# A change to a kernel

A Trainium2 kernel in Tile for eight cores. Each change is traced through the code before it is run; then its result is given, and at the end why.

## The inputs

From the reference program:

~~~python
D_MODEL = 1024
BATCH = 1
SEQ = 2048
DEPTH = 1
D_MIX = D_MODEL
ATT_HEADS = 8
HEAD_DIM = 64
D_ATT = ATT_HEADS * HEAD_DIM
D_CONV = D_MIX - D_ATT
DILATED_PATTERNS = ((128, 1), (512, 4), (2048, 16))
ROPE_THETA = 500000.0
ROT_DIM = HEAD_DIM // 4
CONV_WIDTH = 31
N_MEM = 256
XATT_HEADS = 4
XATT_HEAD_DIM = D_MODEL // XATT_HEADS
D_FF = 4 * D_MODEL
D_IN = 3 * D_ATT + 2 * D_CONV
EPS = 1e-6
NEG_INF = -1e30
kernel_name = "hybrid_dilated_swa_conformer_encoder"
_drawn_inputs = setup_float32
def setup_float32(seed: int = 0) -> dict:
    key = jax.random.key(0)
    ks = jax.random.split(key, 20)
    f32 = jnp.float32
    def w(k, shape, fan_in):
        return jax.random.normal(k, shape, f32) * (fan_in ** -0.5)
    def gain(k, shape):
        return 1.0 + 0.02 * jax.random.normal(k, shape, f32)
    return {
        "x": jax.random.normal(ks[0], (BATCH, SEQ, D_MODEL), f32),
        "mem": jax.random.normal(ks[1], (BATCH, N_MEM, D_MODEL), f32),
        "norm_mix_g": gain(ks[2], (DEPTH, D_MODEL)),
        "w_in": w(ks[3], (DEPTH, D_MODEL, D_IN), D_MODEL),
        "conv_w": w(ks[4], (DEPTH, CONV_WIDTH, D_CONV), CONV_WIDTH),
        "conv_b": 0.02 * jax.random.normal(ks[5], (DEPTH, D_CONV), f32),
        "conv_ln_g": gain(ks[6], (DEPTH, D_CONV)),
        "conv_ln_b": 0.02 * jax.random.normal(ks[7], (DEPTH, D_CONV), f32),
        "w_out": w(ks[8], (DEPTH, D_MIX, D_MODEL), D_MIX),
        "norm_x_g": gain(ks[9], (DEPTH, D_MODEL)),
        "norm_mem_g": gain(ks[10], (DEPTH, D_MODEL)),
        "w_xq": w(ks[11], (DEPTH, D_MODEL, D_MODEL), D_MODEL),
        "w_xk": w(ks[12], (DEPTH, D_MODEL, D_MODEL), D_MODEL),
        "w_xv": w(ks[13], (DEPTH, D_MODEL, D_MODEL), D_MODEL),
        "w_xo": w(ks[14], (DEPTH, D_MODEL, D_MODEL), D_MODEL),
        "norm_mlp_g": gain(ks[15], (DEPTH, D_MODEL)),
        "w_up": w(ks[16], (DEPTH, D_MODEL, D_FF), D_MODEL),
        "w_down": w(ks[17], (DEPTH, D_FF, D_MODEL), D_FF),
        "norm_final_g": gain(ks[18], (D_MODEL,)),
    }
def setup_float32(seed=0):
    import zlib
    import numpy as np
    out = dict(_drawn_inputs(seed))
    spreads = {}
    factors = {'norm_mix_g': 5.658,
     'conv_b': 3.518,
     'conv_ln_g': 5.356,
     'conv_ln_b': 6.51,
     'norm_x_g': 8.0,
     'norm_mem_g': 8.0,
     'norm_mlp_g': 9.89,
     'norm_final_g': 8.463}
    for name, (base, spread) in spreads.items():
        noise = np.random.default_rng([zlib.crc32(name.encode()), seed]).standard_normal(out[name].shape)
        drawn = base * np.exp(spread * noise) if base else spread * noise
        out[name] = __import__('jax').numpy.asarray(drawn.astype(out[name].dtype))
    for name, factor in factors.items():
        out[name] = (out[name] * factor).astype(out[name].dtype)
    return out
def setup_inputs():
    return {k: jnp.asarray(v).astype(jnp.bfloat16) for k, v in setup_float32(0).items()}
~~~

## The kernel

This version passes the check below. Parts that the changes do not touch are left out, as marked.

~~~python
import math
import ml_dtypes
import numpy as np
import concourse.bass as bass
from concourse import mybir
from concourse.libnrt import PhysicalAddress
from concourse.replica_groups import get_dma_mask_from_physical, logical_to_physical_core_id
from concourse.kernels.custom_comms.mesh import tile_mesh_allgather_device, tile_mesh_alltoall_device
BF = mybir.dt.bfloat16
F32 = mybir.dt.float32
HF = mybir.dt.float16
AF = mybir.ActivationFunctionType
ALU = mybir.AluOpType
AX = mybir.AxisListType
G = [list(range(8))]
EPS = 1e-6
NEG = -1e30
ALL = ("core_a", "core_b", "hbm")
def input_shard_spec():
    return {
        "conv_w": (None, None, ALL),
        "conv_b": (None, ALL),
        "mem": (None, "hbm", None),
        "w_xq": (None, None, ("core_a", "core_b")),
        "w_xk": (None, None, ("core_a", "core_b")),
        "w_xv": (None, None, ("core_a", "core_b")),
        "w_xo": (None, ("core_a", "core_b"), None),
    }
def off_of(p):
    return 64 * (p // 64) + 2 * (p % 32) + (p % 64) // 32
def make_consts():
# ... lines 32 to 36 left out
    def band(rel):
        return np.where((rel >= 0) & (rel <= 128), 0.0, NEG)
    m1 = band(koff[None, :] - off[:, None])
    m2 = band(w[None, :] - p[:, None])
    m3 = np.where(np.abs(p[None, :] - p[:, None]) <= 64, 0.0, NEG)
    first, last = w[None, :] < 64, w[None, :] >= 192
    masks["m1"] = m1
    masks["m1F"] = np.where(first, NEG, m1)
    masks["m1L"] = np.where(last, NEG, m1)
    masks["m2"] = m2
    masks["m2F"] = np.where(first, NEG, m2)
    masks["m2L"] = np.where(last, NEG, m2)
    masks["m3"] = m3
    def dup(m, h, other=None):
        r = m[64 * h:64 * h + 64]
        return np.concatenate([r, r if other is None else other[64 * h:64 * h + 64]], 0)
    for h in range(2):
        masks[f"h1{h}"] = dup(m1, h)
        masks[f"h2{h}"] = dup(m2, h)
        masks[f"h3{h}"] = dup(m3, h)
    masks["h1F"] = dup(masks["m1F"], 0, m1)
    masks["h1L"] = dup(m1, 1, masks["m1L"])
    masks["h2F"] = dup(masks["m2F"], 0)
    masks["h2L"] = dup(masks["m2L"], 1)
    cols["ident"] = np.eye(128)
    cols["ident2"] = (p[:, None] % 64 == np.arange(64)[None, :]) * 1.0
    R = np.zeros((128, 128))
# ... lines 64 to 78 left out
    for gi, grp in enumerate((cols, masks)):
        at = 0
        for k, v in grp.items():
            pos[k] = (gi, at, v.shape[1])
            at += v.shape[1]
        arrs.append(np.concatenate(list(grp.values()), axis=1).astype(ml_dtypes.bfloat16))
    half = 8
    freqs = (500000.0 ** (-np.arange(0, 16, 2, dtype=np.float32) / 16)).astype(np.float32)
# ... lines 87 to 93 left out
def kernel(tc, ins, outs):
    nc = tc.nc
    PE, ACT, DVE, POOL, SP = nc.tensor, nc.scalar, nc.vector, nc.gpsimd, nc.sync
# ... lines 97 to 101 left out
    def bcast(ap, axis, n):
        a = ap.unsqueeze(axis)
        shp = list(a.shape)
        shp[axis] = n
        return a.to_broadcast(shp)
    with (
        tc.sbuf_pool(name="pers", bufs=1) as P,
        tc.sbuf_pool(name="wts", bufs=4) as WT,
        tc.psum_pool(name="ps", bufs=4) as PS,
        tc.manual_schedule(engines={mybir.EngineType.PE, mybir.EngineType.Activation, mybir.EngineType.Pool}),
    ):
        def ps_s(name="s", dt=F32, cols=512):
            return PS.tile([128, cols], dt, name=name, tag="s", bufs=4)
        def ps_o(name="o", dt=F32, cols=512):
            return PS.tile([128, cols], dt, name=name, tag="o", bufs=4)
        early_cm = tc.sbuf_pool(name="early", bufs=1)
        E = early_cm.__enter__()
        x_cm = tc.sbuf_pool(name="xpool", bufs=1)
        X = x_cm.__enter__()
        wz = P.tile([128, 512], BF, name="wz")
        DVE.memset(wz[:], 0.0)
        ones2 = P.tile([128, 128], BF, name="ones2")
# ... lines 124 to 126 left out
        win = X.tile([128, 5, 8, 64], BF, name="win")
        wsrc = ins["w_in"][0]
        order = [1, 0, 2, 4, 3]
        def load_win(j):
            ACT.dma_start(
                out=win[:, j],
                in_=wsrc[:, bass.ds(pid_a * 64 + 512 * j, 64)].rearrange("(k p) n -> p k n", p=128),
            )
        load_win(order[0])
        ACT.preload_act_table_set("natural_log_exp_and_others")
        def warm(n, cols=512):
            wp = ps_o("warm")
            for _ in range(n):
                PE.matmul(wp[:, 0:cols], lhsT=wz[:, 0:128], rhs=wz[:, 0:cols], start=True, stop=True)
        warm(20)
        gcol = P.tile([128, 5, 8], BF, name="gcol")
        def wtile(name):
            return WT.tile([128, 8, 1024], BF, name=name, tag="w", bufs=4)
# ... lines 145 to 147 left out
        def load_x(nb, e):
            SP.dma_start_transpose(out=xb[e][nb], in_=xv[e][nb * 256:(nb + 1) * 256, :])
# ... lines 150 to 154 left out
        C = [P.tile([128, c.shape[1]], BF, name=f"consts{i}") for i, c in enumerate(carr)]
# ... lines 156 to 158 left out
        def cc(key):
            g, a, n = cpos[key]
            return C[g][:, a:a + n]
        ident = cc("ident")
        ident2 = cc("ident2")
        identh = P.tile([128, 128], HF, name="identh")
        tabs = X.tile([128, 2, 1024], F32, name="tabs")
        POOL.memset(tabs[:, 0, :], 1.0)
        POOL.memset(tabs[:, 1, :], 0.0)
        vs = E.tile([128, 1280], HF, name="vs")
        kr = E.tile([128, 1280], HF, name="kr")
        U = E.tile([128, 1040], HF, name="U")
# ... lines 171 to 173 left out
        T34 = E.tile([128, 34], BF, name="T34")
# ... lines 175 to 178 left out
        cwr = E.tile([31, 128], BF, name="cwr")
        cb = E.tile([128, 1], BF, name="cb")
        lng = E.tile([128, 2, 8], BF, name="lng")
# ... lines 182 to 186 left out
        cbf = E.tile([128, 1], F32, name="cbf")
        POOL.tensor_copy(cbf[:], cb[:])
        SP.dma_start(out=C[1][:], in_=cdram[1][:, :])
        memT = E.tile([128, 8, 128], BF, name="memT")
        SP.dma_start_transpose(out=memT[:], in_=ins["mem"][0])
        wqT = E.tile([128, 2, 1024], BF, name="wqT")
        SP.dma_start_transpose(out=wqT[:], in_=ins["w_xq"][0])
        wkv = E.tile([128, 2, 8, 256], BF, name="wkv")
        for i, nm in enumerate(("w_xk", "w_xv")):
            SP.dma_start(out=wkv[:, i], in_=ins[nm][0].rearrange("(k p) n -> p k n", p=128))
        wxo = E.tile([128, 2, 1024], BF, name="wxo")
        SP.dma_start(out=wxo[:], in_=ins["w_xo"][0].rearrange("(k p) n -> p k n", p=128))
        gfin = P.tile([128, 1024], BF, name="gfin")
        gfq = P.tile([128, 256], BF, name="gfq")
        quad = P.tile([128, 128], F32, name="quad")
# ... lines 202 to 208 left out
        def load_wo(i):
            for e in range(2):
                SP.dma_start(
                    out=wo[i][64 * e:64 * e + 64],
                    in_=ins["w_out"][0][512 * i:512 * i + 512, :].rearrange("(r d) n -> d r n", d=64),
                )
        load_wo(1)
        def load_w(name, src, gate=None):
            t = wtile(name)
            v = src.rearrange("(k p) n -> p k n", p=128)
            for hh in range(2):
                if gate is not None and gate[hh] is not None:
                    hold(t[:, 4 * hh, 0:1], gate[hh])
                SP.dma_start(out=t[:, 4 * hh:4 * hh + 4, :], in_=v[:, 4 * hh:4 * hh + 4, :])
            return t
        def hold(dst, after):
            ACT.copy(dst, after[:, 0:1])
        epsc = P.tile([128, 4], F32, name="epsc")
# ... lines 227 to 230 left out
        def power(dst, ss, col):
            POOL.tensor_scalar(dst, ss, 1.0 / 1024, EPS, ALU.mult, ALU.add)
            POOL.tensor_tensor(dst, dst, epsc[:, col:col + 1].to_broadcast([128, dst.shape[1]]), op=ALU.pow)
        def scale_win(j):
            DVE.tensor_tensor(win[:, j].bitcast(HF), win[:, j], bcast(gcol[:, 0, :], 2, 64), op=ALU.mult)
        scale_win(order[0])
        rbc = X.tile([128, 1024], F32, name="rbc")
        sqp_cm = tc.sbuf_pool(name="sq", bufs=2)
        SQ = sqp_cm.__enter__()
        qs = X.tile([128, 1024], HF, name="qs")
        ks = X.tile([128, 1024], HF, name="ks")
        av = X.tile([128, 1024], HF, name="av")
        tg = X.tile([128, 1024], HF, name="tg")
        qr = E.tile([128, 1024], HF, name="qr")
        s2t = {}
        def squares(nb, es=(0, 1)):
            for e in es:
                sq = SQ.tile([128, 8, 256], HF, name="sq")
                ACT.activation(sq[:], xb[e][nb], AF.Square, scale=1.0 / 16)
                s4 = SQ.tile([128, 4, 256], HF, name="s4")
                DVE.tensor_tensor(s4[:], sq[:, 0:4, :], sq[:, 4:8, :], op=ALU.add)
                s2t[e, nb] = SQ.tile([128, 2, 256], HF, name="s2", tag="s2", bufs=4)
                DVE.tensor_tensor(s2t[e, nb][:], s4[:, 0:2, :], s4[:, 2:4, :], op=ALU.add)
        def proj(pt, j, nb):
            cs = slice(256 * (nb % 2), 256 * (nb % 2) + 256)
            for k in range(8):
                for e in range(2):
                    PE.matmul(
                        pt[64 * e:64 * e + 64, cs], lhsT=win[:, j, k, :].bitcast(HF), rhs=xb[e][nb][:, k, :],
                        start=(k == 0), stop=(k == 7), skip_group_check=True,
                    )
        def rms(hf):
# ... lines 263 to 272 left out
            lt = SQ.tile([128, 512], F32, name="lt", bufs=1)
            ACT.activation(lt[:], ssp[:], AF.Ln, scale=0.25, bias=epsc[:, 0:1])
            ACT.activation(rbc[:, hs], lt[:], AF.Exp, scale=-0.5)
        def evac_qk(hf, pj):
            hs = slice(512 * hf, 512 * hf + 512)
            DVE.tensor_tensor(ks[:, hs], pj[1][:], rbc[:, hs], op=ALU.mult)
            DVE.scalar_tensor_tensor(qs[:, hs], pj[0][:], 0.125, rbc[:, hs], ALU.mult, ALU.mult)
        def rope(hf, which=(0, 1)):
            hs = slice(512 * hf, 512 * hf + 512)
            for src, dst, o in [((ks, kr, 128), (qs, qr, 0))[w_] for w_ in which]:
                rp = ps_s("rp")
                PE.matmul(rp[:], lhsT=cc("rot"), rhs=src[:, hs], start=True, stop=True)
                t1 = SQ.tile([128, 512], F32, name="t1")
                POOL.tensor_tensor(t1[:], src[:, hs], tabs[:, 0, hs], op=ALU.mult)
                t2 = SQ.tile([128, 512], F32, name="t2", bufs=1)
                DVE.tensor_tensor(t2[:], rp[:], tabs[:, 1, hs], op=ALU.mult)
                DVE.tensor_tensor(dst[:, o + 512 * hf:o + 512 * hf + 512], t1[:], t2[:], op=ALU.add)
        def evac_g(hf, pj):
            hs = slice(512 * hf, 512 * hf + 512)
            DVE.scalar_tensor_tensor(tg[:, hs], pj[4][:], -1.0, rbc[:, hs], ALU.mult, ALU.mult)
            DVE.tensor_scalar(tg[:, hs], tg[:, hs], 80.0, None, ALU.min)
        def gate_g(hf):
            hs = slice(512 * hf, 512 * hf + 512)
            gl = SQ.tile([128, 512], F32, name="gl", bufs=1)
            ACT.activation(gl[:], tg[:, hs], AF.Exp)
            ACT.activation(gl[:], gl[:], AF.Ln, bias=epsc[:, 3:4])
            ACT.activation(tg[:, hs], gl[:], AF.Exp, scale=-1.0)
            DVE.tensor_tensor(U[:, 8 + 512 * hf:520 + 512 * hf], tg[:, hs], av[:, hs], op=ALU.mult)
        def evac_va(hf, pj):
            hs = slice(512 * hf, 512 * hf + 512)
            DVE.tensor_tensor(vs[:, 128 + 512 * hf:640 + 512 * hf], pj[2][:], rbc[:, hs], op=ALU.mult)
            DVE.tensor_tensor(av[:, hs], pj[3][:], rbc[:, hs], op=ALU.mult)
# ... lines 305 to 342 left out
        D = E.tile([128, 34, 64], BF, name="D")
# ... lines 344 to 356 left out
        rope(1, (1,))
        proj(pj1[3], 3, 3)
        D_cps = ps_o("cp")
        for s in range(5):
            PE.matmul(D_cps[:], lhsT=D[:, 2 * s:2 * s + 2, :].rearrange("p a b -> p (a b)"), rhs=U[:, s:s + 512], start=(s == 0), stop=False)
        evac_g(1, pj1)
        evac_va(1, pj1)
        gate_g(1)
        sqp_cm.__exit__(None, None, None)
        x_cm.__exit__(None, None, None)
        y_cm = tc.sbuf_pool(name="ypool", bufs=1, reuse_waits="tile")
        Y = y_cm.__enter__()
        qn = E.tile([128, 16, 2, 32], HF, name="qn")
        kn = E.tile([128, 18, 2, 32], HF, name="kn")
        vn = E.tile([128, 18, 2, 32], HF, name="vn")
        for t in (kn, vn):
            POOL.memset(t[0:64, 0], 0.0)
            POOL.memset(t[64:128, 17], 0.0)
        def blocks(dst, src):
            for e in range(2):
                for h in range(2):
                    rows, er = slice(64 * h, 64 * h + 64), slice(64 * e, 64 * e + 64)
                    o = 1 if h == 0 else 0
                    b0 = 0 if h == 0 else 15
                    POOL.tensor_copy(dst[rows, o:o + 17, e, :], src[er, 128 + 32 * b0:128 + 32 * b0 + 544].rearrange("p (b i) -> p b i", i=32))
        blocks(kn, kr)
        for e in range(2):
            for h in range(2):
                POOL.tensor_copy(qn[64 * h:64 * h + 64, :, e, :], qr[64 * e:64 * e + 64, 512 * h:512 * h + 512].rearrange("p (b i) -> p b i", i=32))
        blocks(vn, vs)
        qnf = qn[:].rearrange("p b e i -> p (b e i)")
        knf = kn[:].rearrange("p b e i -> p (b e i)")
        vnf = vn[:].rearrange("p b e i -> p (b e i)")
        junk_cm = tc.sbuf_pool(name="junk", bufs=2)
        J = junk_cm.__enter__()
        cy = Y.tile([128, 1024], HF, name="cy")
        V1 = E.tile([128, 17, 64], HF, name="V1")
        V2 = E.tile([128, 2, 5, 128], HF, name="V2")
        V3 = E.tile([128, 8, 128], HF, name="V3")
        msq = Y.tile([128, 8, 128], HF, name="msq")
        memg = Y.tile([128, 8, 128], F32, name="memg")
        memn = Y.tile([128, 8, 128], HF, name="memn")
        mrl = E.tile([128, 128], F32, name="mrl")
        kvT = Y.tile([128, 4, 128], HF, name="kvT")
        gmo = Y.tile([128, 1024], HF, name="gmo")
        mmo = Y.tile([128, 1024], HF, name="mmo")
        gm = WT.tile([128, 8, 8, 128], HF, name="gm", tag="w", bufs=4)
        mm_ = WT.tile([128, 8, 1024], HF, name="mm", tag="w", bufs=4)
        cr = P.tile([128, 8, 128], HF, name="cr")
        def fill_v3():
            vt = ps_o("vt", HF, 1024)
            for r8 in range(8):
                PE.transpose(vt[:, 128 * r8:128 * r8 + 128], vs[:, 128 + r8:128 + r8 + 8 * 127 + 1:8], identh)
            ACT.copy(V3[:].rearrange("p a b -> p (a b)"), vt[:])
        def fill_v2(r2):
            vt = ps_o("vt", HF, 1024)
            for j in range(5):
                st = 128 + 2 * (128 * j - 64) + r2
                PE.transpose(vt[:, 128 * j:128 * j + 128], vs[:, st:st + 255:2], identh)
            ACT.copy(V2[:, r2].rearrange("p a b -> p (a b)"), vt[:, 0:640])
        def fill_v1(h):
            vt = ps_o("vt", HF, 1024)
            js = list(range(0, 9)) if h == 0 else list(range(9, 17))
            for i, j in enumerate(js):
                kc = (2 * j - 16 * h) * 64
                PE.transpose(vt[:, 64 * i:64 * i + 64], vnf[64 * h:64 * h + 64, kc:kc + 128], identh[64 * h:64 * h + 64, 64 * h:64 * h + 64])
            ACT.copy(V1[:, js[0]:js[0] + len(js), :].rearrange("p a b -> p (a b)"), vt[:, 0:64 * len(js)])
        cps = {0: D_cps}
        def fill_conv(hf, s0, s1):
            if hf not in cps:
                cps[hf] = ps_o("cp")
            for s in range(s0, s1):
                o0 = 8 + 512 * hf + (s - 8)
                PE.matmul(cps[hf][:], lhsT=D[:, 2 * s:2 * s + 2, :].rearrange("p a b -> p (a b)"), rhs=U[:, o0:o0 + 512], start=(s == 0), stop=(s == 16))
            if s1 == 17:
                ACT.activation(cy[:, 512 * hf:512 * hf + 512], cps[hf][:], AF.Identity, bias=cbf[:])
        def prep_mem():
            ACT.activation(msq[:], memT[:], AF.Square, scale=1.0 / 16)
            POOL.tensor_tensor(memg[:], memT[:], bcast(gcol[:, 3, :], 2, 128), op=ALU.mult)
        def fill_ms():
            mp = ps_o("mp")
            for k in range(8):
                PE.matmul(mp[:, 0:128], lhsT=ones2[:], rhs=msq[:, k, :], start=(k == 0), stop=(k == 7))
            ACT.activation(mrl[:], mp[:, 0:128], AF.Ln, scale=0.25, bias=epsc[:, 0:1])
            ACT.activation(mrl[:], mrl[:], AF.Exp, scale=-0.5)
            POOL.tensor_tensor(memn[:], memg[:], bcast(mrl[:], 1, 8), op=ALU.mult)
        def fill_kv(i):
            if i == 0:
                cps["kv"] = ps_o("kp")
            kp = cps["kv"]
            for d in range(2):
                o = 256 * i + 128 * d
                for k in range(8):
                    PE.matmul(kp[:, o:o + 128], lhsT=wkv[:, i, k, 128 * d:128 * d + 128], rhs=memn[:, k, :], start=(k == 0), stop=(k == 7), skip_group_check=True)
            if i == 1:
                ACT.activation(kvT[:, 0:2].rearrange("p a b -> p (a b)"), kp[:, 0:256], AF.Copy, scale=1.0 / 16)
                ACT.copy(kvT[:, 2:4].rearrange("p a b -> p (a b)"), kp[:, 256:512])
        def fill_g(hf):
            gp = ps_o("gp")
            for k in range(4):
                for d in range(2):
                    kk = 4 * hf + k
                    PE.matmul(gp[:, 128 * k:128 * k + 128], lhsT=wqT[:, d, 128 * kk:128 * kk + 128], rhs=kvT[:, d, :], start=(d == 0), stop=(d == 1), skip_group_check=True)
            ACT.copy(gmo[:, 512 * hf:512 * hf + 512], gp[:])
        def fill_m(hf):
            mp = ps_o("mp2")
            for d in range(2):
                PE.matmul(mp[:], lhsT=kvT[:, 2 + d, :], rhs=wxo[:, d, 512 * hf:512 * hf + 512], start=(d == 0), stop=(d == 1))
            ACT.copy(mmo[:, 512 * hf:512 * hf + 512], mp[:])
        m1 = E.tile([128, 16], F32, name="m1")
        m2 = E.tile([128, 16], F32, name="m2")
        m3 = E.tile([128, 16], F32, name="m3")
        def rowmax(ps_ap, mask, mcol):
            n = mask.shape[1]
            jt = J.tile([128, 256], BF, name="jt")
            DVE.tensor_tensor_reduce(
                out=jt[:, 0:n], in0=ps_ap, in1=mask, scale=1.0, scalar=-3.0e38,
                op0=ALU.add, op1=ALU.max, accum_out=mcol,
            )
        def p3_cols(t, o, e, r8):
            return t[64 * e:64 * e + 64, o + r8:o + r8 + 8 * 127 + 1:8]
        def p2_cols(t, o, e, r2, a0, n):
            st = o + 2 * a0 + r2
            return t[64 * e:64 * e + 64, st:st + 2 * (n - 1) + 1:2]
        def max3(g3):
            sp = [ps_s("a3"), ps_s("a3")]
            for i in range(4):
                r8 = 4 * g3 + i
                for e in range(2):
                    PE.matmul(sp[e][:, 128 * i:128 * i + 128], lhsT=p3_cols(qr, 0, e, r8), rhs=p3_cols(kr, 128, e, r8), start=True, stop=True, skip_group_check=True)
            for e in range(2):
                for i in range(4):
                    r8 = 4 * g3 + i
                    rowmax(sp[e][:, 128 * i:128 * i + 128], cc("m3"), m3[:, 2 * r8 + e:2 * r8 + e + 1])
        def max2(r2, cp):
            sp = [ps_s("a2"), ps_s("a2")]
            for i in range(2):
                c = 2 * cp + i
                for e in range(2):
                    PE.matmul(sp[e][:, 256 * i:256 * i + 256], lhsT=p2_cols(qr, 0, e, r2, 128 * c, 128), rhs=p2_cols(kr, 128, e, r2, 128 * c - 64, 256), start=True, stop=True, skip_group_check=True)
            for e in range(2):
                for i in range(2):
                    c = 2 * cp + i
                    col = (2 * r2 + e) * 4 + c
                    mk = cc("m2F") if c == 0 else cc("m2L") if c == 3 else cc("m2")
                    rowmax(sp[e][:, 256 * i:256 * i + 256], mk, m2[:, col:col + 1])
        def max1(ip):
            sp = [ps_s("a1"), ps_s("a1")]
            for i in range(2):
                for h in range(2):
                    Tl = 2 * ip + i
                    kc = (2 * Tl) * 64
                    PE.matmul(sp[h][:, 256 * i:256 * i + 256], lhsT=qnf[64 * h:64 * h + 64, 128 * Tl:128 * Tl + 128], rhs=knf[64 * h:64 * h + 64, kc:kc + 256], start=True, stop=True, skip_group_check=True)
            for h in range(2):
                for i in range(2):
                    T = 8 * h + 2 * ip + i
                    mk = cc("m1F") if T == 0 else cc("m1L") if T == 15 else cc("m1")
                    rowmax(sp[h][:, 256 * i:256 * i + 256], mk, m1[:, T:T + 1])
        max3(0)
        max3(1)
        fill_conv(0, 5, 9)
        m3b = E.tile([128, 16], BF, name="m3b")
        DVE.tensor_copy(m3b[:], m3[:])
        A3 = Y.tile([128, 128], BF, name="A3")
        for b in range(2):
            POOL.tensor_tensor(
                A3[:, 64 * b:64 * b + 64].rearrange("p (e x i) -> p e x i", e=2, x=4),
                bcast(m3b[:].rearrange("p (i e) -> p e i", e=2), 2, 4),
                cc("s3")[:, 64 * b:64 * b + 64].rearrange("p (e x i) -> p e x i", e=2, x=4),
                op=ALU.mult,
            )
        prep_mem()
        xown = P.tile([128, 2, 1024], BF, name="xown")
        ACT.dma_start(out=xown[:], in_=x[bass.ds(pid_a * 256, 256), :].rearrange("(p e) d -> p e d", e=2))
        max2(0, 0)
        fill_ms()
        fill_conv(0, 9, 13)
        max2(0, 1)
        fill_conv(0, 13, 17)
        max2(1, 0)
        fill_conv(1, 0, 5)
        max2(1, 1)
        fill_conv(1, 5, 10)
        m2b = E.tile([128, 16], BF, name="m2b")
        DVE.tensor_copy(m2b[:], m2[:])
        A2 = Y.tile([128, 4, 128], BF, name="A2")
        for c in range(4):
            for b in range(2):
                POOL.tensor_tensor(
                    A2[:, c, 64 * b:64 * b + 64].rearrange("p (e x i) -> p e x i", e=2, x=16),
                    bcast(m2b[:].rearrange("p (i e c) -> p c e i", e=2, c=4)[:, c], 2, 16),
                    cc("s2")[:, 64 * b:64 * b + 64].rearrange("p (e x i) -> p e x i", e=2, x=16),
                    op=ALU.mult,
                )
        max1(0)
        fill_conv(1, 10, 14)
        max1(1)
        fill_conv(1, 14, 17)
        fill_kv(0)
        hold(wo[0][:, 0, 0:1], cy)
        load_wo(0)
        with nc.allow_non_contiguous_dma(reason="small gain vectors"):
            SP.dma_start(out=gcol[:, 2, :], in_=ins["norm_mlp_g"][0].rearrange("(k p) -> p k", p=128))
        for q in range(4):
            SP.dma_start(out=gfq[32 * q:32 * q + 32, :], in_=ins["norm_final_g"][256 * q:256 * q + 256].unsqueeze(0).to_broadcast([32, 256]))
        SP.dma_start(out=gfin[:], in_=ins["norm_final_g"][:].unsqueeze(0).to_broadcast([128, 1024]))
        tile_mesh_alltoall_device(tc, cr[:], cy[:].rearrange("p (s n) -> p s n", s=8), replica_groups=G)
        max1(2)
        fill_kv(1)
        fill_v3()
        max1(3)
        pm = ps_s("pm")
        PE.matmul(pm[:, 0:16], lhsT=A3[:], rhs=cc("b3"), start=True, stop=True, skip_group_check=True)
        for c in range(4):
            PE.matmul(pm[:, 16 + 4 * c:20 + 4 * c], lhsT=A2[:, c, :], rhs=cc("b2"), start=True, stop=True, skip_group_check=True)
        fill_v2(0)
        fill_v2(1)
        fill_v1(0)
        fill_v1(1)
        fill_g(0)
        fill_g(1)
        uc = Y.tile([128, 8, 128], HF, name="uc")
        usq = Y.tile([128, 8, 128], HF, name="usq")
        crs = E.tile([128, 128], F32, name="crs")
        z0 = Y.tile([128, 8, 128], HF, name="z0")
        zz = Y.tile([128, 8, 128], HF, name="zz")
        zc = Y.tile([128, 8, 128], HF, name="zc")
        zl = Y.tile([128, 8, 128], F32, name="zl")
        sg = Y.tile([128, 8, 128], HF, name="sg")
        cs_ = Y.tile([128, 8, 128], HF, name="cs")
        lnf = E.tile([128, 2, 8], F32, name="lnf")
        mu = E.tile([128, 128], HF, name="mu")
        crh = E.tile([128, 128], HF, name="crh")
        POOL.tensor_copy(lnf[:], lng[:])
        def ln_mean():
            mean = ps_s("mean")
            for r in range(8):
                PE.matmul(mean[:, 0:128], lhsT=cc("lnm"), rhs=cr[:, r, :], start=(r == 0), stop=(r == 7))
            ACT.copy(mu[:], mean[:, 0:128])
            POOL.tensor_tensor(uc[:], cr[:], bcast(mu[:], 1, 8), op=ALU.subtract)
        def ln_sq():
            DVE.scalar_tensor_tensor(usq[:], uc[:], 1.0 / 256, uc[:], ALU.mult, ALU.mult)
        def ln_var():
            var = ps_s("var")
            for r in range(8):
                PE.matmul(var[:, 0:128], lhsT=cc("lnm"), rhs=usq[:, r, :], start=(r == 0), stop=(r == 7))
            ACT.activation(crs[:], var[:, 0:128], AF.Ln, scale=256.0, bias=epsc[:, 0:1])
            ACT.activation(crh[:], crs[:], AF.Exp, scale=-0.5)
            for hh, eng in enumerate((DVE, POOL)):
                hs = slice(4 * hh, 4 * hh + 4)
                eng.tensor_tensor(z0[:, hs], uc[:, hs], bcast(crh[:], 1, 4), op=ALU.mult)
                for r in range(4 * hh, 4 * hh + 4):
                    eng.tensor_scalar(zz[:, r, :], z0[:, r, :], lnf[:, 0, r:r + 1], lnf[:, 1, r:r + 1], ALU.mult, ALU.add)
                eng.tensor_scalar(zc[:, hs], zz[:, hs], -80.0, None, ALU.max)
            gcc.wait_inc(gcc.sems[0], incs[0], acquire=[gma])
            gcc.wait_inc(gcc.sems[1], incs[1], acquire=[mm_[:]])
            gcm.__exit__(None, None, None)
        def ln_s(hh, step):
            hs = slice(4 * hh, 4 * hh + 4)
            if step == 0:
                ACT.activation(zl[:, hs], zc[:, hs], AF.Exp, scale=-1.0)
            elif step == 1:
                ACT.activation(zl[:, hs], zl[:, hs], AF.Ln, bias=epsc[:, 3:4])
            else:
                ACT.activation(sg[:, hs], zl[:, hs], AF.Exp, scale=-1.0)
                DVE.tensor_tensor(cs_[:, hs], sg[:, hs], zz[:, hs], op=ALU.mult)
        m1b = E.tile([128, 16], BF, name="m1b")
        pmx = E.tile([128, 16], F32, name="pmx")
        DVE.tensor_copy(pmx[:], pm[:, 0:16])
        mm = E.tile([128, 16], F32, name="mm")
        DVE.tensor_tensor(mm[:], pmx[:], pm[:, 16:32], op=ALU.max)
        DVE.tensor_copy(m1b[:], m1[:])
        M1b = E.tile([128, 16], BF, name="M1b")
        DVE.tensor_tensor(M1b[:], m1b[:], mm[:], op=ALU.max)
        ln_mean()
        B3 = Y.tile([128, 16, 8], BF, name="B3")
        DVE.tensor_tensor(B3[:], bcast(M1b[:], 2, 8), bcast(cc("u3"), 1, 16), op=ALU.mult)
        B2 = Y.tile([128, 16, 32], BF, name="B2")
        DVE.tensor_tensor(B2[:], bcast(M1b[:], 2, 32), bcast(cc("u2"), 1, 16), op=ALU.mult)
        pm2 = ps_s("pm2")
        M32 = E.tile([128, 48], F32, name="M32")
        for h in range(2):
            for e in range(2):
                PE.matmul(pm2[64 * e:64 * e + 64, 8 * h:8 * h + 8], lhsT=B3[:, 8 * h:8 * h + 8, :].rearrange("p a b -> p (a b)"), rhs=cc("c3")[:, e:16:2], start=True, stop=True, skip_group_check=True)
        for c in range(4):
            for h in range(2):
                for e in range(2):
                    o = 16 + (2 * c + h) * 2
                    PE.matmul(pm2[64 * e:64 * e + 64, o:o + 2], lhsT=B2[:, 4 * c + 2 * h:4 * c + 2 * h + 2, :].rearrange("p a b -> p (a b)"), rhs=cc("c2")[:, e:4:2], start=True, stop=True, skip_group_check=True)
        for b in range(2):
            for z in range(2):
                PE.matmul(pm2[64 * z:64 * z + 64, 32 + 8 * b:40 + 8 * b], lhsT=ident[:, 64 * b:64 * b + 64], rhs=M1b[:, 8 * z:8 * z + 8], start=True, stop=True, skip_group_check=True)
        DVE.tensor_copy(M32[:], pm2[:, 0:48])
        gma = gm[:].rearrange("p r k n -> p r (k n)")
        gcm = tc.collective(replica_groups=G, shared_outs=[gma, mm_[:]], sems=2)
        gcc = gcm.__enter__()
        incs = [gcc.remote_dma_broadcast_einops(gma, gmo[:], remote_sem=gcc.sems[0], repeat="R P F -> S P R F")]
        warm(2)
        num, den = [], []
        def open_sums():
            fill_m(0)
            fill_m(1)
            incs.append(gcc.remote_dma_broadcast_einops(mm_[:], mmo[:], remote_sem=gcc.sems[1], repeat="R P F -> S P R F"))
            for lst, nm in ((num, "num"), (den, "den")):
                lst.extend([ps_o(nm), ps_o(nm)])
        wflip = [0]
        def wprep(masks, mcols):
            wt = J.tile([128, 2, 256], BF, name="wt", tag="wt", bufs=10)
            for h in range(2):
                n = masks[h].shape[1]
                eng = DVE
                wflip[0] += 1
                eng.tensor_scalar(wt[:, h, 0:n], masks[h], M32[:, mcols[h]:mcols[h] + 1], None, ALU.subtract)
            return wt
        def mask_add(sp, o, wt, ko):
            for h in range(2):
                for z in range(2):
                    zr = slice(64 * z, 64 * z + 64)
                    PE.matmul(sp[z][:, o + 64 * h:o + 64 * h + 64], lhsT=wt[zr, h, ko:ko + 128], rhs=ident2[zr], start=False, stop=True, skip_group_check=True)
        def pv(e, bank, cols, V, rhs, st):
            PE.matmul(num[bank][64 * e:64 * e + 64, cols], lhsT=V, rhs=rhs, start=st, stop=True, skip_group_check=True)
        def dv(e, bank, cols, rhs, st):
            PE.matmul(den[bank][64 * e:64 * e + 64, cols], lhsT=ones, rhs=rhs, start=st, stop=True, skip_group_check=True)
        def exps(sp):
            ptile = []
            for z in range(2):
                pt = J.tile([128, 512], HF, name="pt", tag="pt", bufs=6)
                ACT.activation(pt[:], sp[z][:], AF.Exp)
                ptile.append(pt)
            return ptile
        def stage3(g3):
            sp = [ps_s("b3"), ps_s("b3")]
            ws = {}
            for i in range(4):
                r8 = 4 * g3 + i
                ws[i] = wprep([cc("h30"), cc("h31")], [r8, 8 + r8])
            for i in range(4):
                r8 = 4 * g3 + i
                for e in range(2):
                    PE.matmul(sp[e][:, 128 * i:128 * i + 128], lhsT=p3_cols(kr, 128, e, r8), rhs=p3_cols(qr, 0, e, r8), start=(i == 0), stop=False, skip_group_check=True)
            for i in range(4):
                mask_add(sp, 128 * i, ws[i], 0)
            return exps(sp)
        def out3(g3, pt):
            for i in range(4):
                r8 = 4 * g3 + i
                for bk in range(2):
                    cols = slice(r8, r8 + 8 * 63 + 1, 8)
                    for e in range(2):
                        pv(e, bk, cols, V3[:, r8, 64 * e:64 * e + 64], pt[e][:, 128 * i + 64 * bk:128 * i + 64 * bk + 64], r8 == 0)
                    for e in range(2):
                        dv(e, bk, cols, pt[e][:, 128 * i + 64 * bk:128 * i + 64 * bk + 64], r8 == 0)
# ... lines 709 to 724 left out
        def out2(r2, cp, pt):
            for i in range(2):
                c = 2 * cp + i
                st = 256 * (c % 2) + r2
                cols = slice(st, st + 255, 2)
                for jj in range(2):
                    o = 256 * i + 128 * jj
                    for e in range(2):
                        pv(e, c // 2, cols, V2[:, r2, c + jj, 64 * e:64 * e + 64], pt[e][:, o:o + 128], False)
                    for e in range(2):
                        dv(e, c // 2, cols, pt[e][:, o:o + 128], False)
# ... lines 736 to 752 left out
        def out1(ip, pt):
            for h in range(2):
                for i in range(2):
                    Tl = 2 * ip + i
                    cols = slice(64 * Tl, 64 * Tl + 64)
                    T = 8 * h + Tl
# ... lines 759 to 771 left out
        att = Y.tile([128, 1024], HF, name="att")
        def normalise():
            lts = [J.tile([128, 512], F32, name="dl", tag="dl", bufs=2) for _ in range(2)]
            for bk in range(2):
                ACT.activation(lts[bk][:], den[bk][:], AF.Ln)
                for q in range(2):
                    qs_ = slice(256 * q, 256 * q + 256)
                    ACT.activation(lts[bk][:, qs_], lts[bk][:, qs_], AF.Exp, scale=-1.0)
                    o = 512 * bk + 256 * q
                    DVE.tensor_tensor(att[:, o:o + 256], num[bk][:, qs_], lts[bk][:, qs_], op=ALU.mult)
            return lts[1]
        prev = None
        for ji, (st, ou, args) in enumerate(jobs):
            pt = st(*args)
            if prev is not None:
                prev[0](*prev[1], prev[2])
            if ji in steps:
                for fn in steps[ji]:
                    fn()
            prev = (ou, args, pt)
        prev[0](*prev[1], prev[2])
        lt_last = normalise()
        ln_s(1, 1)
        ln_s(1, 2)
        ar = P.tile([128, 8, 128], HF, name="ar")
        wup = [load_w(f"wup{i}", ins["w_up"][0][:, 1024 * i:1024 * i + 1024], gate=(lt_last, None) if i == 0 else None) for i in range(4)]
        tile_mesh_alltoall_device(tc, ar[:], att[:].rearrange("p (s n) -> p s n", s=8), replica_groups=G)
        hp = [[ps_s("hp"), ps_s("hp")] for _ in range(2)]
        h1 = P.tile([128, 2, 1024], HF, name="h1")
        def h1_out(nh):
            for e in range(2):
                (DVE.tensor_copy if e == 0 else ACT.copy)(h1[:, e, 512 * nh:512 * nh + 512], hp[e][nh][:])
        def out_mm(src, w, nh, rs_, last):
            for r in rs_:
                for e in range(2):
                    PE.matmul(
                        hp[e][nh][:], lhsT=src[64 * e:64 * e + 64, r, :], rhs=w[64 * e:64 * e + 64, r, 512 * nh:512 * nh + 512],
                        start=False, stop=(last and r == 7), skip_group_check=True,
                    )
        for nh in range(2):
            for e in range(2):
                PE.matmul(hp[e][nh][:], lhsT=ident, rhs=xown[:, e, 512 * nh:512 * nh + 512], start=True, stop=False, skip_group_check=True)
        for hh in range(2):
            for nh in range(2):
                out_mm(cs_, wo[1], nh, range(4 * hh, 4 * hh + 4), False)
        junk_cm.__exit__(None, None, None)
        y_cm.__exit__(None, None, None)
        early_cm.__exit__(None, None, None)
        late_cm = tc.sbuf_pool(name="late", bufs=2)
        L = late_cm.__enter__()
        gcf = P.tile([128, 8], F32, name="gcf")
        POOL.tensor_copy(gcf[:], gcol[:, 2, :])
        q4 = L.tile([128, 32], F32, name="q4", bufs=1)
        POOL.tensor_tensor(q4[:], ident[:, 0:32], ident[:, 32:64], op=ALU.add)
        POOL.tensor_tensor(q4[:], q4[:], ident[:, 64:96], op=ALU.add)
        POOL.tensor_tensor(q4[:], q4[:], ident[:, 96:128], op=ALU.add)
        for q in range(4):
            POOL.tensor_copy(quad[:, 32 * q:32 * q + 32], q4[:])
        def trans_pe(h, e, half):
            tp = ps_o("tp", HF, 1024)
            for k in range(4):
                kk = 4 * half + k
                PE.transpose(tp[:, 128 * k:128 * k + 128], h[:, e, 128 * kk:128 * kk + 128], identh)
            return tp
        def trans_x(e, half):
            tp = trans_pe(h1, e, half)
            DVE.tensor_tensor(hT[e][:, 4 * half:4 * half + 4, :], tp[:, 0:512].rearrange("p (k n) -> p k n", k=4), bcast(gcol[:, 1, 4 * half:4 * half + 4], 2, 128), op=ALU.mult)
        def trans(h, e, half, hT):
            tp = trans_pe(h, e, half)
            DVE.tensor_tensor(hT[:, 4 * half:4 * half + 3, :], tp[:, 0:384].rearrange("p (k n) -> p k n", k=3), bcast(gcol[:, 2, 4 * half:4 * half + 3], 2, 128), op=ALU.mult)
            for k in range(3, 4):
                kk = 4 * half + k
                ACT.activation(hT[:, kk, :], tp[:, 128 * k:128 * k + 128], AF.Copy, scale=gcf[:, kk:kk + 1])
        def row_scale(h, e, col):
            jk = L.tile([128, 1024], BF, name="jk", bufs=2)
            ss = L.tile([128, 1], F32, name="ss", bufs=6)
            rs = L.tile([128, 1], F32, name="rs", bufs=6)
            ACT.activation(jk[:], h[:, e, :], AF.Square, accum_out=ss[:])
            power(rs[:], ss[:], col)
            return rs
        ss1 = [L.tile([128, 2], F32, name="ss1") for _ in range(2)]
        def h1_squares(nh):
            for e in range(2):
                jk = L.tile([128, 1024], BF, name="jk", bufs=2)
                ACT.activation(jk[:, 0:512], h1[:, e, 512 * nh:512 * nh + 512], AF.Square, accum_out=ss1[e][:, nh:nh + 1])
                if nh == 1:
                    rs1[e] = L.tile([128, 1], F32, name="rs", bufs=6)
                    POOL.tensor_tensor(ss1[e][:, 0:1], ss1[e][:, 0:1], ss1[e][:, 1:2], op=ALU.add)
                    power(rs1[e][:], ss1[e][:, 0:1], 1)
        hT = [L.tile([128, 8, 128], HF, name="hT") for _ in range(2)]
        rs1 = [None, None]
        pr = [L.tile([128, 4, 256], HF, name="pr") for _ in range(2)]
        pn = [L.tile([128, 4, 256], HF, name="pn") for _ in range(2)]
        nm = [L.tile([128, 4], F32, name="nm") for _ in range(2)]
        dn = [L.tile([128, 4], F32, name="dn") for _ in range(2)]
        rd = [L.tile([128, 4], F32, name="rd") for _ in range(2)]
        h2 = L.tile([128, 2, 1024], HF, name="h2", bufs=1)
        scs = {}
        def x_g(e, half, hh):
            if half == 0:
                scs[e, hh] = ps_s("sc")
            for k in range(4 * half, 4 * half + 4):
                PE.matmul(scs[e, hh][:].rearrange("p (r n) -> p r n", r=4), lhsT=hT[e][:, k, :], rhs=gm[:, 4 * hh:4 * hh + 4, k, :], start=(k == 0), stop=(k == 7), skip_group_check=True)
        def x_s(e, hh):
            sc = scs[e, hh]
            hc = slice(2 * hh, 2 * hh + 2)
            DVE.reduce_max(nm[e][:, hc], sc[:].rearrange("p (a b) -> p a b", a=2), axis=AX.X)
            DVE.tensor_scalar(nm[e][:, hc], nm[e][:, hc], rs1[e][:], -1.0, ALU.mult, ALU.mult)
            for i in range(2):
                hd = 2 * hh + i
                ACT.activation(pr[e][:, hd, :], sc[:, 256 * i:256 * i + 256], AF.Exp, bias=nm[e][:, hd:hd + 1], scale=rs1[e][:], accum_out=dn[e][:, hd:hd + 1])
            DVE.reciprocal(rd[e][:, hc], dn[e][:, hc])
            for i in range(2):
                hd = 2 * hh + i
                DVE.tensor_scalar(pn[e][:, hd, :], pr[e][:, hd, :], rd[e][:, hd:hd + 1], None, ALU.mult)
        pT = [L.tile([128, 8, 128], HF, name="pT") for _ in range(2)]
        tps = {}
        def x_t(e, hh):
            if hh == 0:
                tps[e] = ps_o("ptp", HF, 1024)
            for hd in (2 * hh, 2 * hh + 1):
                for t in range(2):
                    o = 256 * hd + 128 * t
                    PE.transpose(tps[e][:, o:o + 128], pn[e][:, hd, 128 * t:128 * t + 128], identh)
            (ACT.copy if hh else DVE.tensor_copy)(pT[e][:, 4 * hh:4 * hh + 4, :].rearrange("p a b -> p (a b)"), tps[e][:, 512 * hh:512 * hh + 512])
        def x_o(e, nh):
            xp = ps_s("xp")
            for k in range(8):
                PE.matmul(xp[:], lhsT=pT[e][:, k, :], rhs=mm_[:, k, 512 * nh:512 * nh + 512], start=(k == 0), stop=(k == 7))
            DVE.tensor_tensor(h2[:, e, 512 * nh:512 * nh + 512], xp[:], h1[:, e, 512 * nh:512 * nh + 512], op=ALU.add)
        warm(3)
        out_mm(ar, wo[0], 0, range(8), True)
        h1_out(0)
        h1_squares(0)
        out_mm(ar, wo[0], 1, range(4), True)
        trans_x(0, 0)
        out_mm(ar, wo[0], 1, range(4, 8), True)
        h1_out(1)
        h1_squares(1)
        trans_x(1, 0)
        x_g(0, 0, 0)
        trans_x(0, 1)
        x_g(0, 0, 1)
        trans_x(1, 1)
        x_g(0, 1, 0)
        x_s(0, 0)
        x_g(0, 1, 1)
        x_s(0, 1)
        x_g(1, 0, 0)
        x_g(1, 0, 1)
        x_t(0, 0)
        x_g(1, 1, 0)
        x_s(1, 0)
        x_t(0, 1)
        x_g(1, 1, 1)
        x_s(1, 1)
        x_o(0, 0)
        x_t(1, 0)
        x_o(0, 1)
        x_t(1, 1)
        mT = [L.tile([128, 8, 128], HF, name="mT") for _ in range(2)]
        trans(h2, 0, 0, mT[0])
        x_o(1, 0)
        trans(h2, 0, 1, mT[0])
        x_o(1, 1)
        rs2 = [None, None]
        rs2[0] = row_scale(h2, 0, 2)
        wdn = [load_w(f"wdn{i}", ins["w_down"][0][1024 * i:1024 * i + 1024, :]) for i in range(4)]
        hid = [L.tile([128, 32, 128], BF, name=f"hid{e}", bufs=1) for e in range(2)]
        def mlp_up(fc, e, only):
            for hf in (only,):
                up = ps_s("up")
                for ff in range(4):
                    f = 4 * hf + ff
                    for k in range(8):
                        PE.matmul(up[:, 128 * ff:128 * ff + 128], lhsT=wup[fc][:, k, 128 * f:128 * f + 128], rhs=mT[e][:, k, :], start=(k == 0), stop=(k == 7), skip_group_check=True)
                rl = L.tile([128, 512], BF, name="rl", bufs=3)
                ACT.activation(rl[:], up[:], AF.Relu)
                f0 = 8 * fc + 4 * hf
                DVE.tensor_tensor(hid[e][:, f0:f0 + 4, :].rearrange("p a b -> p (a b)"), up[:], rl[:], op=ALU.mult)
        mlp_up(0, 0, 0)
        trans(h2, 1, 0, mT[1])
        trans(h2, 1, 1, mT[1])
        mlp_up(0, 0, 1)
        rs2[1] = row_scale(h2, 1, 2)
# ... lines 957 to 961 left out
        ga0 = L.tile([128, 8, 1024], BF, name="ga0", bufs=1)
        gac = [L.tile([128, 8, 256], BF, name=f"gac{c}", bufs=1) for c in range(4)]
        def gather0(ci, dst_tile, ob, dst_rows):
            for arm in tc.SwitchCoreId([mybir.EngineType.Pool, mybir.EngineType.SP], n=128):
# ... lines 966 to 969 left out
                cc_.remote_dma(
                    dst_tile[:, me, :], ob[:], remote_sem=cc_.sems[ci], pid=root.pnc, routing_id=arm.pa.rid,
                    dma_engine_mask=masks_[me],
                )
                if me == 0:
                    cc_.wait_inc(cc_.sems[ci], sum(bin(m).count("1") for m in masks_), acquire=[dst_tile[:]])
                    for o_, i_ in dst_rows(dst_tile):
                        SP.dma_start(out=o_, in_=i_)
        h2s = L.tile([128, 4, 256], HF, name="h2s", bufs=1)
        rs2s = L.tile([128, 4], F32, name="rs2s", bufs=1)
        with nc.allow_non_contiguous_dma(reason="row scales"):
            for q in range(4):
                for c in range(4):
                    SP.dma_start(out=h2s[32 * q:32 * q + 32, c, :], in_=h2[32 * c:32 * c + 32, 1, 256 * q:256 * q + 256])
                    SP.dma_start(out=rs2s[32 * q:32 * q + 32, c:c + 1], in_=rs2[1][32 * c:32 * c + 32, :])
        cc_cm = tc.collective(replica_groups=G, shared_outs=[ga0[:]] + [g[:] for g in gac], sems=5)
        cc_ = cc_cm.__enter__()
        ov = out.rearrange("(r p e) d -> e p r d", r=8, e=2)
        h3 = L.tile([128, 1024], F32, name="h3", bufs=1)
# ... lines 989 to 994 left out
        jk = L.tile([128, 1024], BF, name="jk", bufs=2)
        ss = L.tile([128, 1], F32, name="ss", bufs=6)
        rs = L.tile([128, 1], F32, name="rs", bufs=6)
        ACT.activation(jk[:], h3[:], AF.Square, accum_out=ss[:])
        power(rs[:], ss[:], 1)
        ob = L.tile([128, 1024], BF, name="ob", bufs=1)
        DVE.scalar_tensor_tensor(ob[:], h3[:], rs[:], gfin[:], ALU.mult, ALU.mult)
        gather0(0, ga0, ob, lambda t: [(ov[0], t[:])])
        def down_chunk(c, dc, fs):
            for f in fs:
                for q in range(4):
                    PE.matmul(
                        dc[32 * q:32 * q + 32, 0:256], lhsT=hid[1][:, f, 32 * c:32 * c + 32], rhs=wdn[f // 8][:, f % 8, 256 * q:256 * q + 256],
                        start=(f == 0), stop=(f == 31), skip_group_check=True,
                    )
        def chunk_h3(c, dc):
            h3c = L.tile([128, 256], F32, name="h3c", bufs=2)
            DVE.scalar_tensor_tensor(h3c[:], dc[:, 0:256], rs2s[:, c:c + 1], h2s[:, c, :], ALU.mult, ALU.add)
            jc = L.tile([128, 256], BF, name="jc", bufs=2)
            sc_ = L.tile([128, 1], F32, name="sc_", bufs=2)
            ACT.activation(jc[:], h3c[:], AF.Square, accum_out=sc_[:])
            return h3c, sc_
        def chunk_out(c, h3c, sc_):
            sp_ = ps_s("ssum")
            PE.matmul(sp_[:, 0:1], lhsT=quad[:], rhs=sc_[:], start=True, stop=True)
            rc = L.tile([128, 2], F32, name="rc", bufs=2)
            ACT.activation(rc[:, 0:1], sp_[:, 0:1], AF.Ln, scale=1.0 / 1024, bias=epsc[:, 0:1])
            ACT.activation(rc[:, 1:2], rc[:, 0:1], AF.Exp, scale=-0.5)
            oc = L.tile([128, 256], BF, name="oc", bufs=4)
            DVE.scalar_tensor_tensor(oc[:], h3c[:], rc[:, 1:2], gfq[:], ALU.mult, ALU.mult)
            gather0(1 + c, gac[c], oc, lambda t, c=c: [(ov[1][32 * c:32 * c + 32, :, 256 * q:256 * q + 256], t[32 * q:32 * q + 32]) for q in range(4)])
# ... lines 1026 to 1033 left out
        chunk_out(*done)
        cc_cm.__exit__(None, None, None)
        late_cm.__exit__(None, None, None)
~~~

## The check

Each version is built for the chip and then run in the instruction-level simulator with its race detector on. The run must end, and the outputs must be finite and agree with the reference within bounds. A version can fail by a data race, a semaphore race, a deadlock, NaN or inf, wrong values, a read of memory that it has not written, or a refusal by the build. The simulator fills memory that was never written with NaN and refuses most reads of bytes that still belong to an earlier tile. Tile gives a tile its slot at its first write; tiles of one tag take their slots in the order in which the code first writes them, while other ready work may be reordered; a deadlock over slots is found when the kernel is built. The race detector takes semaphore waits and drains, with what follows from them, as order. Queue order serves between TensorE's matmuls and transposes, except in the row-tile case below; on another engine it does not order a compute instruction's write after an earlier compute instruction's read, whatever the distance. It also counts as data races, when nothing orders them, two engines on one PSUM bank and 32-partition quadrant, reads included; two matmuls from different row tiles of one tiling mode into one bank and quadrant; and two Pool instructions in which different Q7 cores both read or both write the same 16 partitions, the cores being counted from each operand's start partition. A wait on an engine's compute instruction covers its earlier compute instructions. Most reads of SBUF or PSUM bytes last written under another tensor's name are refused, padding included.

## Change 1, to the kernel above

~~~diff
--- before.py
+++ after.py
@@ -399,9 +399,9 @@
         mrl = E.tile([128, 128], F32, name="mrl")
         kvT = Y.tile([128, 4, 128], HF, name="kvT")
         gmo = Y.tile([128, 1024], HF, name="gmo")
-        mmo = Y.tile([128, 1024], HF, name="mmo")
+        mmo = P.tile([128, 1024], HF, name="mmo")
         gm = WT.tile([128, 8, 8, 128], HF, name="gm", tag="w", bufs=4)
-        mm_ = WT.tile([128, 8, 1024], HF, name="mm", tag="w", bufs=4)
+        mm_ = P.tile([128, 8, 1024], HF, name="mm")
         cr = P.tile([128, 8, 128], HF, name="cr")
         def fill_v3():
             vt = ps_o("vt", HF, 1024)
@@ -564,11 +564,15 @@
         max1(2)
         fill_kv(1)
         fill_v3()
-        max1(3)
         pm = ps_s("pm")
         PE.matmul(pm[:, 0:16], lhsT=A3[:], rhs=cc("b3"), start=True, stop=True, skip_group_check=True)
         for c in range(4):
             PE.matmul(pm[:, 16 + 4 * c:20 + 4 * c], lhsT=A2[:, c, :], rhs=cc("b2"), start=True, stop=True, skip_group_check=True)
+        pmx = E.tile([128, 16], F32, name="pmx")
+        DVE.tensor_copy(pmx[:], pm[:, 0:16])
+        mm = E.tile([128, 16], F32, name="mm")
+        DVE.tensor_tensor(mm[:], pmx[:], pm[:, 16:32], op=ALU.max)
+        max1(3)
         fill_v2(0)
         fill_v2(1)
         fill_v1(0)
@@ -578,11 +582,11 @@
         uc = Y.tile([128, 8, 128], HF, name="uc")
         usq = Y.tile([128, 8, 128], HF, name="usq")
         crs = E.tile([128, 128], F32, name="crs")
-        z0 = Y.tile([128, 8, 128], HF, name="z0")
+        z0 = usq
         zz = Y.tile([128, 8, 128], HF, name="zz")
         zc = Y.tile([128, 8, 128], HF, name="zc")
         zl = Y.tile([128, 8, 128], F32, name="zl")
-        sg = Y.tile([128, 8, 128], HF, name="sg")
+        sg = usq
         cs_ = Y.tile([128, 8, 128], HF, name="cs")
         lnf = E.tile([128, 2, 8], F32, name="lnf")
         mu = E.tile([128, 128], HF, name="mu")
@@ -609,7 +613,6 @@
                     eng.tensor_scalar(zz[:, r, :], z0[:, r, :], lnf[:, 0, r:r + 1], lnf[:, 1, r:r + 1], ALU.mult, ALU.add)
                 eng.tensor_scalar(zc[:, hs], zz[:, hs], -80.0, None, ALU.max)
             gcc.wait_inc(gcc.sems[0], incs[0], acquire=[gma])
-            gcc.wait_inc(gcc.sems[1], incs[1], acquire=[mm_[:]])
             gcm.__exit__(None, None, None)
         def ln_s(hh, step):
             hs = slice(4 * hh, 4 * hh + 4)
@@ -620,14 +623,8 @@
             else:
                 ACT.activation(sg[:, hs], zl[:, hs], AF.Exp, scale=-1.0)
                 DVE.tensor_tensor(cs_[:, hs], sg[:, hs], zz[:, hs], op=ALU.mult)
-        m1b = E.tile([128, 16], BF, name="m1b")
-        pmx = E.tile([128, 16], F32, name="pmx")
-        DVE.tensor_copy(pmx[:], pm[:, 0:16])
-        mm = E.tile([128, 16], F32, name="mm")
-        DVE.tensor_tensor(mm[:], pmx[:], pm[:, 16:32], op=ALU.max)
-        DVE.tensor_copy(m1b[:], m1[:])
         M1b = E.tile([128, 16], BF, name="M1b")
-        DVE.tensor_tensor(M1b[:], m1b[:], mm[:], op=ALU.max)
+        DVE.tensor_tensor(M1b[:], m1[:], mm[:], op=ALU.max)
         ln_mean()
         B3 = Y.tile([128, 16, 8], BF, name="B3")
         DVE.tensor_tensor(B3[:], bcast(M1b[:], 2, 8), bcast(cc("u3"), 1, 16), op=ALU.mult)
@@ -648,15 +645,12 @@
                 PE.matmul(pm2[64 * z:64 * z + 64, 32 + 8 * b:40 + 8 * b], lhsT=ident[:, 64 * b:64 * b + 64], rhs=M1b[:, 8 * z:8 * z + 8], start=True, stop=True, skip_group_check=True)
         DVE.tensor_copy(M32[:], pm2[:, 0:48])
         gma = gm[:].rearrange("p r k n -> p r (k n)")
-        gcm = tc.collective(replica_groups=G, shared_outs=[gma, mm_[:]], sems=2)
+        gcm = tc.collective(replica_groups=G, shared_outs=[gma], sems=1)
         gcc = gcm.__enter__()
         incs = [gcc.remote_dma_broadcast_einops(gma, gmo[:], remote_sem=gcc.sems[0], repeat="R P F -> S P R F")]
         warm(2)
         num, den = [], []
         def open_sums():
-            fill_m(0)
-            fill_m(1)
-            incs.append(gcc.remote_dma_broadcast_einops(mm_[:], mmo[:], remote_sem=gcc.sems[1], repeat="R P F -> S P R F"))
             for lst, nm in ((num, "num"), (den, "den")):
                 lst.extend([ps_o(nm), ps_o(nm)])
         wflip = [0]
@@ -814,6 +808,12 @@
         for hh in range(2):
             for nh in range(2):
                 out_mm(cs_, wo[1], nh, range(4 * hh, 4 * hh + 4), False)
+            if hh == 0:
+                fill_m(0)
+                fill_m(1)
+                mcm = tc.collective(replica_groups=G, shared_outs=[mm_[:]], sems=1)
+                mcc = mcm.__enter__()
+                inc_m = mcc.remote_dma_broadcast_einops(mm_[:], mmo[:], remote_sem=mcc.sems[0], repeat="R P F -> S P R F")
         junk_cm.__exit__(None, None, None)
         y_cm.__exit__(None, None, None)
         early_cm.__exit__(None, None, None)
@@ -908,6 +908,8 @@
         out_mm(ar, wo[0], 1, range(4, 8), True)
         h1_out(1)
         h1_squares(1)
+        mcc.wait_inc(mcc.sems[0], inc_m, acquire=[mm_[:]])
+        mcm.__exit__(None, None, None)
         trans_x(1, 0)
         x_g(0, 0, 0)
         trans_x(0, 1)
~~~

### Trace

1. Hunks in order.
 - `mmo` moves from Y to P (2 KiB). `mm_` moves from WT tag "w" to P (16 KiB).
 - `pm`, `pmx` and `mm` move ahead of `max1(3)` (PSUM tag "s").
 - `z0` and `sg` become names for `usq`.
 - The wait on `gcc.sems[1]` goes.
 - `m1b` goes, and `M1b` reads `m1` in F32.
 - `gcm` has one shared output and one semaphore.
 - `fill_m` and the `mm_` broadcast leave `open_sums` for the loop over `out_mm(cs_, wo[1], ...)`, under a new collective `mcm`.
 - The wait and exit of `mcm` come after `h1_squares(1)`.

2. Space: does P's extra 18 KiB fit, against 6 KiB taken from Y?
 - P: wz 1024, ones2 256, gcol 96, identh 256, gfin 2048, gfq 512, quad 512, epsc and gcf 64, cr 2048, xown 4096, ar 2048, h1 4096, mm 16384, mmo 2048. That is 35488. The masks C[1] add 3968 columns, 7936 bytes. C[0] is partly unseen, about 1.6 KiB by the keys in use.
 - WT is 65536. E's printed tiles come to about 48128. P, WT and E together are about 158.8 thousand bytes.
 - Y is now cy 2048, msq 2048, memg 4096, memn 2048, kvT 1024, gmo 2048, A3 256, A2 1024, uc 2048, usq 2048, zz 2048, zc 2048, zl 4096, cs 2048, B3 256, B2 1024, att 2048, which is 32256. J is jt 1024, wt 10240, pt 6144, dl 4096, which is 21504. The sum is about 212.6 thousand, against about 212,800.
 - In the X phase, X has 25600 and SQ 26624, provided `xb` is not in X (its lines are left out; it is used as bare views). The sum is about 211.0 thousand.
 - The late phase is about 110.7 thousand plus L of some 96 thousand, so about 206.5 thousand.
 - The printed lines do not show an overflow, but the margin is thin and the total rests on omitted widths. This stays an open risk.

3. Tag "w" has four slots. Does losing `mm_` change who waits? `gm` is followed in first-write order by `wup0`, whose first write is `hold(t[:, 4 * hh, 0:1], gate[hh])` on ACT. One slot is no longer held by `mm_`, so that copy waits only for old contents and for `lt_last`. `wup1` to `wup3` can take the slots of `wo[1]`, `wo[0]` and `gm`, which end at `out_mm(cs_, ...)`, `out_mm(ar, ...)` and `x_g(1, 1, 1)`. None of those readers needs `wup`. The `wdn` tiles then follow readers of `wup`. No cycle appears.

4. `pm` in tag "s". `max1(1)` and `max1(2)` take two slots each, and `pm` takes one that `max1(1)` used once DVE's `rowmax` has read it. `max1(3)` then needs two: the other slot of `max1(1)` and one from `max1(2)`. Both are freed by DVE reads that do not depend on `max1(3)`. `A3` and `A2` were written by Pool before `max1(0)`, so the `pm` matmuls have their operands. `pm` is read by `DVE.tensor_copy(pmx[:], pm[:, 0:16])` and by the max. The max has one PSUM tensor, `pm[:, 16:32]`, beside SBUF `pmx`, so the PSUM page's limit of one PSUM tensor input for VectorE is kept.

5. Does `M1b` change value? Before, m1 was rounded to bf16, then the max was taken and rounded. Now the max is taken in fp32 and rounded. Rounding is monotone, so round(max(round(a), b)) equals round(max(a, b)). An F32 input with a BF output is what `DVE.tensor_copy(m1b[:], m1[:])` already was. All 16 columns of `m1` come from `max1(0)` to `max1(3)`, still ahead in the code.

6. The aliases on `usq`.
 - `ln_sq` writes all of it; the eight `var` matmuls read it.
 - `z0[:, 0:4]` is then written by DVE and `z0[:, 4:8]` by Pool, both needing `crh`, which comes through `crs` from `var`. So the PE reads are over.
 - Each engine reads its own half into `zz`, then makes `zc` from `zz`.
 - `ACT.activation(sg[:, hs], zl[:, hs], ...)` overwrites a half only after `zl` from `zc` from `zz`, which follows the `z0` reads; it is also one tensor, so the tracked write-after-read applies.
 - `cs_` reads `sg` after that. Half 1's `sg` does not touch half 0. No stale value, and the bytes keep one name.

7. The first collective. `incs` has one element and `ln_var` waits on `incs[0]` with `sems=1`. No printed line reads `incs[1]` or `gcc.sems[1]` any more. `gm` is still acquired before `gcm.__exit__`. Where `ln_var` and `open_sums` fall in `steps` is left out, but the removed pieces go together.

8. `fill_m` at its new place: who holds tag "o"? `num` and `den` fill all four slots. `normalise()` precedes, and its last DVE and ACT reads free them, with no need of `fill_m`. So `mp2` twice waits for `normalise` and goes on. `kvT` (Y) and `wxo` (E) are read before `y_cm.__exit__` and `early_cm.__exit__`. The `hp` groups left open lie in tag "s", so the `start=True` of `mp2` clears other banks.

9. `mmo` is written by `ACT.copy` in two halves, 0:512 and 512:1024, and sent whole. Its DMA may still run after Y closes, but `mmo` is in P, so no later tile takes its bytes. `mm_` is in P and no earlier tile held that slot; the eight arriving rows cover [128, 8, 1024].

10. Can the new wait hang? Each core sends from `mmo`, which needs PE, ACT and the finished `normalise`. The wait stands after `h1_squares(1)`, by which point the Pool `power` calls for `rs1` have been issued, and every send is earlier in the code than any `mcc.wait_inc`. If the send were queued on SP behind loads for `wup2` or `wup3`, those wait for `wo[0]` and `gm`; their readers `out_mm(ar, ...)` and `x_g` need `ar`, `hT` and `gm`, not `mm_`. No loop closes there either.

11. The first reader of `mm_` is `x_o(0, 0)`, well after `mcc.wait_inc(mcc.sems[0], inc_m, acquire=[mm_[:]])`. One broadcast uses one semaphore in its own collective, with the increment count taken from `inc_m`. No second increment can meet that wait in the printed code. The later `cc_cm` opens after `mcm.__exit__`.

12. Weighing: no race, deadlock or changed value is found. The riskiest access is the remote write into `mm_` with its read in `x_o`, closed by the `acquire=[mm_[:]]` wait. The remaining doubt is space, with a Y-phase sum a few hundred bytes under the limit on an estimated C[0]. The forecast is that it passes, with a refusal for space as the chief alternative.

Verdict before the run: it passes the check (chance of passing: 74 in 100).

### Result

The version passed the check.

## Why change 1 passed

A near version deadlocked:

~~~text
concourse.bass_interp.DeadlockException: Deadlock detected!
Tile wup3_1847 (needed by I-1848, InstDMACopy from kernel.py::222) is waiting for a slot of tag 'w' of pool 'wts' (bufs=4); all of that tag's slots are held by gm_735, wup0_1837, wup1_1841, wup2_1844.
If the tiles on a line above must be live at the same time, raise bufs= for their tag or give some of them another tag.
Core 0, ins I-1889, InstRemoteDMABroadcastHostgenTriggerAnt from kernel.py::815 deadlocked waiting for instruction I-1848, InstDMACopy from kernel.py::222 to start in instruction I-1889
[cut]
~~~

From that version to this one:

~~~diff
--- before.py
+++ after.py
@@ -402,5 +402,5 @@
         mmo = P.tile([128, 1024], HF, name="mmo")
         gm = WT.tile([128, 8, 8, 128], HF, name="gm", tag="w", bufs=4)
-        mm_ = WT.tile([128, 8, 1024], HF, name="mm", tag="w", bufs=4)
+        mm_ = P.tile([128, 8, 1024], HF, name="mm")
         cr = P.tile([128, 8, 128], HF, name="cr")
         def fill_v3():
@@ -583,9 +583,9 @@
         usq = Y.tile([128, 8, 128], HF, name="usq")
         crs = E.tile([128, 128], F32, name="crs")
-        z0 = Y.tile([128, 8, 128], HF, name="z0")
+        z0 = usq
         zz = Y.tile([128, 8, 128], HF, name="zz")
         zc = Y.tile([128, 8, 128], HF, name="zc")
         zl = Y.tile([128, 8, 128], F32, name="zl")
-        sg = Y.tile([128, 8, 128], HF, name="sg")
+        sg = usq
         cs_ = Y.tile([128, 8, 128], HF, name="cs")
         lnf = E.tile([128, 2, 8], F32, name="lnf")
~~~

The place most likely to break is the moved broadcast into `mm_`. It now stands after the four `wup` loads in the code. The deciding rule comes from the statement of the check: tiles of one tag are first written in code order.

In the near version `mm_` was still in tag "w", so its first write had to follow that of `wup3`. The message shows this: I-1889 waits for I-1848 (`SP.dma_start` in `load_w`) to start, and `wup3` waits for a slot held by `gm`, `wup0`, `wup1` and `wup2`.

The message does not print the rest of the ring. Likely it is this: Pool is scheduled manually, so later Pool work such as `power` for `rs1` stays behind the unsent broadcast. `x_s` needs `rs1`, `x_t(0, 0)` needs `pn`, and on PE it precedes `x_g(1, 1, 1)`, the last reader of `gm`. So `gm` never frees its slot.

`mm_ = P.tile([128, 8, 1024], HF, name="mm")` takes the broadcast out of that order: it needs no "w" slot, and `wup3` can wait for `gm` alone.

In the kernel before the change `mm_` also sat in tag "w", but `open_sums` sent it ahead of the `wup` loads. The deadlock arises while building, so nothing reaches a chip.

The trace in hindsight. Steps 3 and 9 decided it: without `mm_`, the waits in tag "w" close no cycle, and `mm_` has its own place in P. They did not spell out that in the old tag the send would queue behind `wup3`; step 10 tried only an SP queue.

The recount agrees: 35488 for the listed P tiles, 3968 mask columns, 48128, 32256 and 21504.

Step 2 rested on left-out widths, and step 10's "If the send were queued on SP" was a guess. By default `wait_inc` executes nothing and holds no engine; later accesses to `mm_` on this core wait for the count, so the call itself holds no queue and its place after the `power` calls proved nothing. The pass settles the doubt over space and the aliases in this simulator.

To carry over. When a change moves a tile's first write past other loads of the same pool tag, replay that tag's slots in the new first-write order, and check whether the holder of the last slot can be freed without the moved instruction or work queued behind it.
